# A change to a kernel

A Trainium2 kernel in raw Bass. Each change is traced through the code before it is run; then its result is given, and at the end why.

## The inputs

From the reference program:

~~~python
D_MODEL = 1024
BATCH = 1
SEQ = 1024
DEPTH = 1
CHUNK = 64
N_META = 16
SSD_PAD = (-N_META) % CHUNK
D_MIX = 2 * D_MODEL
D_A = D_MIX // 4
D_B = D_MIX // 2
D_C = D_MIX // 4
CONV_A_K = 3
SSM_HEAD_DIM = 64
SSM_HEADS = D_B // SSM_HEAD_DIM
SSM_GROUPS = 2
SSM_HPG = SSM_HEADS // SSM_GROUPS
SSM_STATE = 128
SSM_CONV_K = 4
CONF_K = 31
NORM_EPS = 1e-6
LN_EPS = 1e-5
IN_SIZES = [D_A, D_A, D_A, D_A,
            D_B, D_B, SSM_GROUPS * SSM_STATE, SSM_GROUPS * SSM_STATE, SSM_HEADS,
            D_C, D_C, D_C]
N_IN = int(sum(IN_SIZES))
IN_SPLITS = [int(v) for v in np.cumsum(IN_SIZES)[:-1]]
kernel_name = "hybrid_conv_ssd_conformer_trunk"
_drawn_inputs = setup_inputs
def setup_inputs(seed: int = 0) -> dict:
    key = jax.random.key(seed)
    ks = jax.random.split(key, 20)
    f32 = jnp.float32
    x = jax.random.normal(ks[0], (BATCH, SEQ, D_MODEL), f32)
    meta = jax.random.normal(ks[1], (N_META, D_MODEL), f32)
    pre_g = 1.0 + 0.05 * jax.random.normal(ks[2], (DEPTH, D_MODEL), f32)
    post_g = 1.0 + 0.05 * jax.random.normal(ks[3], (DEPTH, D_MODEL), f32)
    w_in = jax.random.normal(ks[4], (DEPTH, D_MODEL, N_IN), f32) * D_MODEL ** -0.5
    w_out = jax.random.normal(ks[5], (DEPTH, D_MIX, D_MODEL), f32) * D_MIX ** -0.5
    conv_a_w = jax.random.normal(ks[6], (DEPTH, CONV_A_K, D_A), f32) * CONV_A_K ** -0.5
    n_xbc = D_B + 2 * SSM_GROUPS * SSM_STATE
    ssm_conv_w = jax.random.normal(ks[7], (DEPTH, SSM_CONV_K, n_xbc), f32) * SSM_CONV_K ** -0.5
    ssm_conv_b = 0.02 * jax.random.normal(ks[8], (DEPTH, n_xbc), f32)
    dt0 = jnp.exp(jax.random.uniform(ks[9], (DEPTH, SSM_HEADS), f32, math.log(1e-3), math.log(1e-1)))
    dt_bias = dt0 + jnp.log(-jnp.expm1(-dt0))
    a_log = jnp.log(jax.random.uniform(ks[10], (DEPTH, SSM_HEADS), f32, 1.0, 16.0))
    d_skip = 1.0 + 0.1 * jax.random.normal(ks[11], (DEPTH, SSM_HEADS), f32)
    ssm_norm_g = 1.0 + 0.05 * jax.random.normal(ks[12], (DEPTH, D_B), f32)
    conf_conv_w = jax.random.normal(ks[13], (DEPTH, CONF_K, D_C), f32) * CONF_K ** -0.5
    conf_conv_b = 0.02 * jax.random.normal(ks[14], (DEPTH, D_C), f32)
    conf_ln_g = 1.0 + 0.05 * jax.random.normal(ks[15], (DEPTH, D_C), f32)
    conf_ln_b = 0.02 * jax.random.normal(ks[16], (DEPTH, D_C), f32)
    return {"x": x, "meta": meta, "pre_g": pre_g, "post_g": post_g, "w_in": w_in, "w_out": w_out,
            "conv_a_w": conv_a_w, "ssm_conv_w": ssm_conv_w, "ssm_conv_b": ssm_conv_b,
            "dt_bias": dt_bias, "a_log": a_log, "d_skip": d_skip, "ssm_norm_g": ssm_norm_g,
            "conf_conv_w": conf_conv_w, "conf_conv_b": conf_conv_b,
            "conf_ln_g": conf_ln_g, "conf_ln_b": conf_ln_b}
def setup_inputs(seed=0):
    import zlib
    import numpy as np
    out = dict(_drawn_inputs(seed))
    spreads = {}
    factors = {'ssm_conv_b': 3.322,
     'conf_conv_b': 8.0,
     'conf_ln_g': 5.828,
     'conf_ln_b': 27.045,
     'ssm_norm_g': 3.367}
    for name, (base, spread) in spreads.items():
        noise = np.random.default_rng([zlib.crc32(name.encode()), seed]).standard_normal(out[name].shape)
        drawn = base * np.exp(spread * noise) if base else spread * noise
        out[name] = __import__('jax').numpy.asarray(drawn.astype(out[name].dtype))
    for name, factor in factors.items():
        out[name] = (out[name] * factor).astype(out[name].dtype)
    return out
~~~

## The kernel

This version passes the check below. Parts that the changes do not touch are left out, as marked.

~~~python
from contextlib import ExitStack
import concourse.bass as bass
from concourse import mybir
ALU = mybir.AluOpType
ACT = mybir.ActivationFunctionType
F32 = mybir.dt.float32
F32R = mybir.dt.float32r
P = 128
D = 1024
META = 16
SEQ = 1024
L = META + SEQ
KD = D // P
TOK = SEQ // P
D_A = D_C = 512
D_B = 1024
N_A, N_B, N_C = D_A // P, D_B // P, D_C // P
N_Y = N_A + N_B + N_C
HEADS, HD = 16, 64
GROUPS = 2
HPG = HEADS // GROUPS
GT = N_B // GROUPS
KA, KS, KC = 3, 4, 31
HALF = 512
NORM_EPS, LN_EPS = 1e-6, 1e-5
FULL = [(0, 348), (348, 346), (694, 346)]
REAL = [(META, HALF), (META + HALF, HALF)]
CREDIT = 1
class Phase:
    def __init__(self, before, rounds, slots, chunks, banks=None):
        self.rounds, self.slots, self.chunks = rounds, slots, chunks
        self.tile0 = before.tile0 + before.rounds * len(before.slots) if before else 0
        self.chunk0 = before.chunk0 + before.rounds * before.per_round if before else 0
# ... lines 34 to 36 left out
    def tile(self, i, p):
        return self.tile0 + i * len(self.slots) + p
    def chunk(self, i, q):
        return self.chunk0 + i * self.per_round + q
    def first(self, p):
        return sum(map(len, self.chunks[:p]))
# ... lines 43 to 45 left out
PH_FIRST = Phase(None, 1, [0, 1, 2], [FULL] * 3)
PH_XC = Phase(PH_FIRST, 3, [0, 1, 2, 0, 1], [FULL] * 5)
PH_X3 = Phase(PH_XC, 1, [0, 1, 2], [FULL] * 3)
PH_AS = Phase(PH_X3, 4, [0, 1, 0, 1], [FULL, FULL, REAL, REAL], [0, 1, 2, 0, 1, 2, 0, 1, 2, 3])
# ... lines 50 to 52 left out
BY_TOKEN = (6, 7)
# ... lines 54 to 56 left out
PRM = {}
# ... lines 58 to 60 left out
    PRM[_name] = (sum(n for _, n in PRM.values()), _n)
N_PRM = sum(n for _, n in PRM.values())
def hybrid_mixer_kernel(nc, xT, x, w_tiles, params, post_g, acum_dram, out):
    ctx = ExitStack()
    BASE = 288
    def at(name, offset, shape, dtype=F32):
        return nc.alloc_sbuf_tensor_at(name, shape, dtype, offset=4 * (BASE + offset))
    h_hi = at("h_hi", 0, [P, KD, L], F32R)
# ... lines 69 to 76 stand in the diff
    lo_a = at("lo_a", YA, [P, N_A, SEQ], F32R)
    lo_b = at("lo_b", XBC, [P, N_B, L], F32R)
    lo_c = at("lo_c", YC, [P, N_C, SEQ], F32R)
# ... lines 80 to 82 left out
    w_raw = at("w_raw", o, [P, 3, 1024])
    w_lo = at("w_lo", o, [P, 3, 1024], F32R)
    w_hi = at("w_hi", o + 3072, [P, 3, 1024], F32R)
# ... lines 86 to 92 stand in the diff
                        ("credits", [P, 16])]:
        n = 1
        for s in shape[1:]:
# ... lines 96 to 98 left out
    ones_d, ones_c, ones, tri, ident, mask4 = (small[n] for n in ("ones_d", "ones_c", "ones", "tri", "ident", "mask4"))
    prm, cur_ssm, cur_conf, cur_a = (small[n] for n in ("prm", "cur_ssm", "cur_conf", "cur_a"))
    dts, cur_dt, a_neg, dt_dec, r_b, ssq, ssq0, r_out, r_in, r_c, credits = (
        small[n] for n in ("dts", "cur_dt", "a_neg", "dt_dec", "r_b", "ssq", "ssq0", "r_out", "r_in", "r_c", "credits"))
    W = o
    x_in = at("x_in", KD * L, [P, KD, L])
# ... lines 105 to 121 stand in the diff
    ea = at("ea", W + 4096, [P, N_B, P])
    xd = [at("xd0", W + 5120, [P, HPG, HD]), at("xd1", W + 8368, [P, HPG, HD])]
    xdd = [at("xdd0", W + 5632, [P, HPG, HD]), at("xdd1", W + 8880, [P, HPG, HD])]
# ... lines 125 to 127 left out
    ytmp = at("ytmp", W + 9392, [P, GT, P])
# ... lines 129 to 131 left out
    sqs = at("sqs", W + 3072, [P, SEQ])
    csq = at("csq", W + 4096, [P, N_C, SEQ])
    diag_c = at("diag_c", W + 8192, [P, TOK, P])
# ... lines 135 to 144 stand in the diff
        return ctx.enter_context(nc.semaphore(name))
    prm_in, w_in = sem("prm_in"), [sem(f"w_in{s}") for s in range(3)]
    xch_in = [sem(f"xch_in{n}") for n in range(3)]
    consts = sem("consts")
    sq_done, stat_done, sd_done, diag_done, rbc_done, hn_done, hhi_done, h_ready = map(
        sem, ("sq_done", "stat_done", "sd_done", "diag_done", "rbc_done", "hn_done", "hhi_done", "h_ready"))
    whi_done, wlo_done = sem("whi_done"), sem("wlo_done")
    in_done, in_evac = sem("in_done"), sem("in_evac")
    dve_step = sem("dve_step")
    dtT_done, dt_abs, dt_act, sp_abs, dt_den, dt_ready = map(
# ... lines 155 to 161 stand in the diff
    turn_done, bcb_done, xd_done, m_done, scan_done, y_done, st_done = map(
        sem, ("turn_done", "bcb_done", "xd_done", "m_done", "scan_done", "y_done", "st_done"))
    au_done, aconv_done, ab_done, ya_done = map(sem, ("au_done", "aconv_done", "ab_done", "ya_done"))
    cmean_done, cmid_done, csq_done, cvar_done, csd_done, cdiag_done, crbc_done, cnorm_done, csilu_done, yc_done = map(
        sem, ("cmean_done", "cmid_done", "csq_done", "cvar_done", "csd_done", "cdiag_done", "crbc_done",
              "cnorm_done", "csilu_done", "yc_done"))
    zb_done, sqs_done, bms_done, bsd_done, rb_done = map(sem, ("zb_done", "sqs_done", "bms_done", "bsd_done", "rb_done"))
    yhi_done, ylo_done, out_done, pass_done, part_done, sum_done = map(
        sem, ("yhi_done", "ylo_done", "out_done", "pass_done", "part_done", "sum_done"))
    ssq_done, ssq0_done, osd_done, x_tm_in, pg_in, scaled_done, fin_done, saved = (
        sem("ssq_done"), sem("ssq0_done"), sem("osd_done"), [sem("x_tm_in0"), sem("x_tm_in1")], sem("pg_in"),
# ... lines 173 to 191 left out
    def _(eng):
        def load_w(slot, tile):
            src = w_tiles[tile] if isinstance(tile, int) else w_tiles[bass.ds(tile, 1)].rearrange("o p n -> p (o n)")
# ... lines 195 to 200 left out
        def next_w(ph, i, p):
            eng.wait_ge(in_done, ph.chunk(i, ph.first(p)))
            last = p + 1 == len(ph.slots)
# ... lines 204 to 212 left out
        eng.dma_start(acum_dram, acum_rows[:]).then_inc(rows_saved, 16)
        eng.wait_ge(rows_saved, 16)
        eng.wait_ge(scan_done, CREDIT)
        def load_decays(m):
            for g in range(GROUPS):
# ... lines 218 to 223 stand in the diff
                eng.dma_start(ea[HD * h:HD * (h + 1)], src.partition_broadcast(HD)).then_inc(ea_in, 16)
        with eng.Fori(0, PH_AS.rounds) as j:
            load_decays(j * 2)
# ... lines 227 to 275 left out
        eng.affine_select(out=ident[:], in_=ident[:], compare_op=ALU.not_equal, fill=1.0, base=0,
                          pattern=[[-1, P]], channel_multiplier=1).then_inc(consts, 1)
        eng.affine_select(out=tri[:], in_=tri[:], compare_op=ALU.is_ge, fill=0.0, base=0,
                          pattern=[[1, P]], channel_multiplier=-1).then_inc(consts, 1)
        eng.affine_select(out=mask4[:, 2:4, :], in_=mask4[:, 2:4, :], compare_op=ALU.is_ge, fill=0.0, base=0,
                          pattern=[[0, 2], [1, P]], channel_multiplier=-1).then_inc(consts, 1)
    @block.scalar
    def _(eng):
# ... lines 284 to 287 left out
        def split_next(ph, i, p):
            if p + 1 < len(ph.slots):
                split_w(ph.slots[p + 1], ph.loads(i, p + 1))
            else:
                split_w(0, ph.loads0[0] + (i + 1) * ph.slots.count(0) + 1)
        def evac(ph, i, q, dst, func=ACT.Copy, rows=P, bias=0.0):
            p = next(p for p in range(len(ph.slots) - 1, -1, -1) if q >= ph.first(p))
            a, w = ph.chunks[p][q - ph.first(p)]
            eng.wait_ge(in_done, ph.chunk(i, q) + 1)
            act(dst, ps[0:rows, ph.banks[q], 0:w], func, bias=bias).then_inc(in_evac, 1)
# ... lines 298 to 303 left out
        def rms(n):
            eng.wait_ge(stat_done, n + 1)
            act(r_in[:, 3 * n:3 * n + 3], ps[:, bO, 3 * n:3 * n + 3], ACT.Sqrt, bias=prm_col("norm_eps")).then_inc(sd_done, 1)
        def head_in(n):
            a, w = FULL[n]
            eng.wait_ge(hn_done, n + 1)
            act(h_hi[:, :, a:a + w], x_in[:, :, a:a + w], ACT.Copy).then_inc(hhi_done, 1)
        def first_out(n):
            a, w = FULL[n]
# ... lines 313 to 319 stand in the diff
        split_w(0, 1)
        rms(0)
        squares(1)
# ... lines 323 to 333 left out
        split_w(0, 2)
        eng.wait_ge(dt_abs, 1)
        act(sp[1][:], sp[0][:], ACT.Abs).then_inc(sp_abs, 1)
# ... lines 337 to 386 stand in the diff
                    act(e[g][:], e[g][:], ACT.Exp).then_inc(exp_done, 1)
            def exp_off(m):
# ... lines 389 to 395 stand in the diff
                a, w = FULL[q]
                lo, s = max(a, META - PAD_A), META - PAD_A
                eng.wait_ge(in_done, ph.chunk(j, q) + 1)
                act(t1[:, lo - s:a + w - s], ps[:, ph.banks[q], lo - a:w], ACT.Copy).then_inc(in_evac, 1)
                if q == 1:
                    exps(m)
            exp_off(m)
            split_next(ph, j, 1)
            eng.wait_ge(ab_done, CREDIT + j)
# ... lines 405 to 412 stand in the diff
                a, w = REAL[q]
                evac(ph, j, 6 + q, t2[:, a:a + w])
                if q == 0:
# ... lines 416 to 499 left out
    def _(eng):
        mm = eng.matmul
# ... lines 502 to 509 left out
        def chunk(ph, i, p, q, bank, a, w):
            if q == ph.first(p):
                eng.wait_ge(wlo_done, ph.tile(i, p) + 1)
            eng.wait_ge(in_evac, ph.chunk(i, q) - 2)
            products(ph.slots[p], bank, a, w)
        def tile(ph, i, p, between=()):
            for n, (a, w) in enumerate(ph.chunks[p]):
                q = ph.first(p) + n
                chunk(ph, i, p, q, ph.banks[q], a, w)
                if n < len(between) and between[n]:
                    between[n]()
        eng.wait_ge(consts, 10)
        def stats(n):
            eng.wait_ge(sq_done, n + 1)
            for c, a in enumerate(stat_tokens(*FULL[n])):
                for k in range(KD):
                    last = mm(ps[:, bO, 3 * n + c:3 * n + c + 1], sq_in[:, k, a:a + P], ones_d[:, 0:1],
                              start=(k == 0), stop=(k == KD - 1))
            last.then_inc(stat_done, 1)
        def spread(n):
            eng.wait_ge(diag_done, n + 1)
            for c, a in enumerate(stat_tokens(0, FULL[n][1])):
                last = mm(ps[:, 4 + n, a:a + P], ones[:], diag_in[:, c, :], start=True, stop=True)
            last.then_inc(rbc_done, 1)
        def first(n, p):
            eng.wait_ge(h_ready, n + 1)
            if n == 0:
                eng.wait_ge(wlo_done, p + 1)
            else:
                eng.wait_ge(in_evac, 3 * n + p - 2)
            products(p, p, *FULL[n])
# ... lines 541 to 552 left out
        eng.wait_ge(in_evac, 8)
        eng.transpose(ps[0:META, bO, 0:HEADS], dt_cm[:, 0:META], ident[0:HEADS, 0:HEADS])
        for m in range(TOK):
            last = eng.transpose(ps[:, bO, HEADS * (m + 1):HEADS * (m + 2)], dt_cm[:, META + m * P:META + (m + 1) * P],
                                 ident[0:HEADS, 0:HEADS])
        last.then_inc(dtT_done, 1)
# ... lines 559 to 597 stand in the diff
                last.then_inc(turn_done, 1)
            def scan(m, g):
                eng.wait_ge(m_done, m * GROUPS + g + 1)
                eng.wait_ge(y_done, CREDIT + m * GROUPS + g)
# ... lines 602 to 604 left out
                if g == 0:
                    eng.wait_ge(bcb_done, m + 1)
                eng.wait_ge(st_done, m * GROUPS + g + 1)
                for t in range(GT):
                    mm(ps[:, bO, P * t:P * (t + 1)],
                       state[:, HPG * g + 2 * t:HPG * g + 2 * t + 2, :].rearrange("p h d -> p (h d)"),
                       bc_st[:, 2 + g, :], start=True, stop=True)
# ... lines 612 to 622 stand in the diff
            for n in range(N_C):
                last = mm(ps[:, bX + h, :], ones_c[:], y_c[:, n, HALF * h:HALF * (h + 1)], start=(n == 0), stop=(n == N_C - 1))
        last.then_inc(cmean_done, 1)
        tile(PH_Z0, 0, 0)
        tile(PH_Z0, 0, 1)
        eng.wait_ge(csq_done, N_C)
        for t in range(TOK):
            for n in range(N_C):
                last = mm(ps[:, bX, t:t + 1], csq[:, n, P * t:P * (t + 1)], ones_c[:, 0:1], start=(n == 0), stop=(n == N_C - 1))
        last.then_inc(cvar_done, 1)
        tile(PH_Z0, 0, 2)
        eng.wait_ge(cdiag_done, 1)
        for h in range(2):
            last = mm(ps[:, bY + h, :], ones[:], diag_c[:, 4 * h:4 * h + 4, :].rearrange("p t l -> p (t l)"), start=True, stop=True)
# ... lines 637 to 641 left out
        for t in range(TOK):
            last = mm(ps[:, bX, t:t + 1], sqs[:, P * t:P * (t + 1)], ones_d[:, 0:1], start=True, stop=True)
# ... lines 644 to 646 left out
        with eng.Fori(0, 2) as h:
# ... lines 648 to 654 left out
            for n in range(BY_TOKEN[0]):
                eng.wait_ge(wlo_done, PH_OUT.tile(h, n) + 1)
                for kk in range(2):
                    opens, closes = (n, kk) in ((0, 0), (4, 0)), (n, kk) == (3, 1)
                    eng.wait_ge(ylo_done, 2 * n + kk + 1)
                    for t in range(TOK):
# ... lines 661 to 667 left out
                        last = out_products(n, kk, t, opens, closes)
# ... lines 669 to 674 left out
            for t in range(TOK):
                for n in BY_TOKEN:
                    for kk in range(2):
                        last = out_products(n, kk, t, closes=(n, kk) == (BY_TOKEN[1], 1))
                last.then_inc(pass_done, 1)
    @block.vector
    def _(eng):
        class Steps:
            def __init__(self):
                self.done, self.i, self.per, self.n = 0, None, 0, 0
            def enter(self, i, per):
                self.done, self.i, self.per, self.n = self.done + self.n, i, per, 0
# ... lines 687 to 707 stand in the diff
            eng.wait_ge(sd_done, n + 1)
            step(eng.reciprocal(r, r))
            if n:
                eng.wait_ge(rbc_done, n)
            after()
            eng.tensor_tensor(diag_in[:], ident[:].unsqueeze(1).broadcast_to([P, 3, P]),
                              r.unsqueeze(2).broadcast_to([P, 3, P]), ALU.mult).then_inc(diag_done, 1)
        def normal(n):
            a, w = FULL[n]
            eng.wait_ge(rbc_done, n + 1)
            for k in range(KD):
                last = eng.scalar_tensor_tensor(x_in[:, k, a:a + w], x_in[:, k, a:a + w], prm_col("pre_g", k), ps[:, 4 + n, 0:w],
# ... lines 720 to 734 left out
        rest_w(1, 1)
        rest_w(2, 2)
        rest_in(1)
# ... lines 738 to 753 stand in the diff
        eng.tensor_copy(sp[0][:, HEADS:NDT], ps[:, bO, HEADS:NDT]).then_inc(dt_abs, 1)
        eng.wait_ge(dt_abs, 1)
        after()
# ... lines 757 to 773 left out
        dt_all = dts[:, 0].rearrange("p c h -> p (c h)")
        step(eng.scalar_tensor_tensor(dt_all, sp[3][:], 2.0, sp[5][:], ALU.mult, ALU.add))
        after()
# ... lines 777 to 838 stand in the diff
        step(eng.tensor_copy(flat[3], ps[:, bX, 256:256 + NDT]))
# ... lines 840 to 863 stand in the diff
            m = j * 2
            def segs(m, g):
                eng.wait_ge(e_in[g], m * 16 + 16)
                for h in range(HPG):
                    ins = eng.tensor_scalar(e[g][:, h, :], e[g][:, h, :], cur_dt[:, 1, HPG * g + h:HPG * g + h + 1], 0.0,
                                            ALU.subtract, ALU.min)
# ... lines 870 to 878 stand in the diff
                eng.wait_ge(xd_done, CREDIT + m * GROUPS + g + 1)
                step(eng.tensor_tensor(xdd[g][:], xd[g][:], cur_dt[:, 2, hs].unsqueeze(2).broadcast_to([P, HPG, HD]), ALU.mult))
                eng.wait_ge(exp_done, m * GROUPS + g + 1)
                eng.wait_ge(bcb_done, m + 1)
                eng.tensor_tensor(e[g][:], e[g][:], b_cb[:, 2 + g, :].unsqueeze(1).broadcast_to([P, HPG, P]), ALU.mult).then_inc(m_done, 1)
            def current(m):
                eng.wait_ge(st_done, m * GROUPS + 1)
                step(eng.tensor_copy(cur_dt[:], dts[:, :, bass.ds(m + 1, 1), :].rearrange("p a o h -> p a (o h)")))
                after()
            def finish(m, g):
                eng.wait_ge(scan_done, CREDIT + m * GROUPS + g + 1)
# ... lines 890 to 895 left out
                step(eng.tensor_tensor(ytmp[:], ytmp[:], ps[:, bY, :].rearrange("p (t l) -> p t l", t=GT), ALU.add))
                eng.tensor_tensor(st, st, ps[:, bS, :].rearrange("p (h d) -> p h d", d=HD), ALU.add).then_inc(st_done, 1)
# ... lines 898 to 918 stand in the diff
            s = META - PAD_A
# ... lines 920 to 925 stand in the diff
            step(eng.tensor_scalar(ya, t1[:, 0:SEQ], cur_a[:, 0:1], None, ALU.mult))
            after()
            step(eng.scalar_tensor_tensor(ya, t1[:, 1:1 + SEQ], cur_a[:, 1:2], ya, ALU.mult, ALU.add))
            after()
            eng.scalar_tensor_tensor(ya, t1[:, 2:2 + SEQ], cur_a[:, 2:3], ya, ALU.mult, ALU.add).then_inc(aconv_done, 1)
            rest_next(ph, j, 3)
            eng.wait_ge(in_evac, ph.chunk(j, 8))
            eng.wait_ge(aconv_done, j + 1)
            eng.tensor_tensor(ya, ya, t2[:, META:L], ALU.mult).then_inc(ab_done, 1)
            finish(m + 1, 0)
            finish(m + 1, 1)
            eng.wait_ge(in_evac, ph.chunk(j, 10))
# ... lines 938 to 1055 left out
        at, n = PRM[name]
# ... lines 1057 to 1063 left out
    at = PRM["gain"][0] + N_A
# ... lines 1065 to 1080 left out
~~~

## The check

Each version is built for the chip and then run in the instruction-level simulator with its race detector on. The run must end, and the outputs must be finite and agree with the reference within bounds. A version can fail by a data race, a semaphore race, a deadlock, NaN or inf, wrong values, a read of memory that it has not written, or a refusal by the build. The simulator fills memory that was never written with NaN and refuses most reads of bytes that still belong to an earlier tile.

## Change 1, to the kernel above

~~~diff
--- before.py
+++ after.py
@@ -69,8 +69,14 @@
     h_lo = at("h_lo", KD * L, [P, KD, L], F32R)
     y_hi = at("y_hi", 0, [P, N_Y, SEQ], F32R)
     o = 2 * KD * L
-    YA, XBC = o, o + N_A * SEQ
+    PAD_C = KC - 1 - META
+    U_STRIDE = (PAD_C + L + 7) // 8 * 8
+    U_BEFORE = 3 * U_STRIDE - 3 * SEQ
+    U = o
+    YA = U + U_BEFORE
+    XBC = U + 4 * U_STRIDE
     YC = XBC + 12 * L
+    u4 = at("u4", U, [P, 4 * U_STRIDE])
     y_a = at("y_a", YA, [P, N_A, SEQ])
     xbc = at("xbc", XBC, [P, 12, L])
     y_c = at("y_c", YC, [P, N_C, SEQ])
@@ -86,7 +92,7 @@
     o += 6144
     small = {}
     for name, shape in [("ones_d", [P, P]), ("ones_c", [P, P]), ("ones", [P, P]), ("tri", [P, P]), ("ident", [P, P]),
-                        ("mask4", [P, 4, P]), ("prm", [P, N_PRM]), ("cur_ssm", [P, 8]), ("cur_conf", [P, KC + 1]),
+                        ("mask4", [P, 4, P]), ("prm", [P, N_PRM]), ("cur_ssm", [P, 3 * (KS + 1)]), ("cur_conf", [P, KC + 1]),
                         ("cur_a", [P, 4]), ("dts", [P, 4, TOK + 1, HEADS]), ("cur_dt", [P, 4, HEADS]),
                         ("a_neg", [P, HEADS]), ("dt_dec", [P, HEADS]), ("r_b", [P, TOK]), ("ssq", [P, 2 * TOK]),
                         ("ssq0", [P, TOK]), ("r_out", [P, TOK]), ("r_in", [P, 9]), ("r_c", [P, TOK]),
@@ -105,17 +111,16 @@
     sq_in = at("sq_in", 0, [P, KD, L])
     diag_in = at("diag_in", W + 8384, [P, 3, P])
     dt_cm = at("dt_cm", W + 9088, [HEADS, L])
-    acum_rows = at("acum_rows", W, [HEADS, SEQ])
+    acum_rows = at("acum_rows", W + 8368, [HEADS, SEQ])
     NDT = (TOK + 1) * HEADS
     sp = [at(f"sp{n}", W + 10144 + NDT * n, [P, NDT]) for n in range(6)]
-    xr = [at(f"xr{b}", W + 1048 * b, [P, KS - 1 + L]) for b in range(2)]
-    acc = [at(f"acc{b}", W + 2096 + 1040 * b, [P, L]) for b in range(2)]
-    PAD_C = KC - 1 - META
-    UC = [W + 4176, W + 8368]
-    uc2 = at("uc", UC[0], [P, UC[1] - UC[0] + PAD_C + L])
-    sg = at("sg", W + 5232, [P, L])
+    xr = [at(f"xr{b}", W + 1048 * b, [P, KS - 1 + L]) for b in range(3)]
+    acc = [at(f"acc{b}", W + 3144 + 1040 * b, [P, L]) for b in range(3)]
+    sg = at("sg", W + 6272, [P, L])
+    odd = at("odd", W + 7312, [P, SEQ])
+    b_meta = at("b_meta", W + 6272, [META, GROUPS, P])
+    xdt0 = at("xdt0", W + 7312, [META, HEADS, HD])
     e = [at(f"e{g}", W + 1024 * g, [P, HPG, P]) for g in range(2)]
-    xdt0 = at("xdt0", W + 1024, [META, HEADS, HD])
     xs_st = at("xs_st", W + 2048, [P, N_B, P])
     bc_st = at("bc_st", W + 3072, [P, 4, P])
     b_cb = at("b_cb", W + 3584, [P, 4, P])
@@ -135,10 +140,10 @@
     ob = at("ob", W, [P, TOK, D])
     branches = [at(f"branches{b}", W + 8192 + 512 * b, [P, HALF]) for b in range(2)]
     junk = at("junk", W + 9216, [P, HALF])
-    pg = at("pg", W + 10240, [P, D])
+    pg = at("pg", W + 9728, [P, D])
     x_tm = at("x_tm", N_A * SEQ, [P, TOK, D])
     ps = ctx.enter_context(nc.psum_tensor("ps", [P, 8, HALF], F32))
-    bX, bS, bY, bO = 4, 5, 6, 7
+    bB, bX, bS, bY, bO = 3, 4, 5, 6, 7
     def prm_col(name, j=0, n=1):
         return prm[:, PRM[name][0] + j:PRM[name][0] + j + n]
     def sem(name):
@@ -155,7 +160,7 @@
         sem, ("dtT_done", "dt_abs", "dt_act", "sp_abs", "dt_den", "dt_ready"))
     cum_done, cum_copied, diff_done, dec_done, cumT_done, rows_ready, rows_saved = map(
         sem, ("cum_done", "cum_copied", "diff_done", "dec_done", "cumT_done", "rows_ready", "rows_saved"))
-    metaT_done, meta_ready = map(sem, ("metaT_done", "meta_ready"))
+    meta_ready = sem("meta_ready")
     ssm_conv, ssm_silu, u_done, conf_done = map(sem, ("ssm_conv", "ssm_silu", "u_done", "conf_done"))
     e_in, ea_in = [sem("e_in0"), sem("e_in1")], sem("ea_in")
     staged, seg_done, exp_done, ea_exp = map(sem, ("staged", "seg_done", "exp_done", "ea_exp"))
@@ -218,6 +223,7 @@
                 eng.wait_ge(scan_done, CREDIT + m * GROUPS)
                 src = acum_dram[HPG * g:HPG * (g + 1), bass.ds(m * P, P)]
                 eng.dma_start(e[g][:], src.partition_broadcast(P)).then_inc(e_in[g], 16)
+            eng.wait_ge(ssm_silu, CREDIT + 12)
             eng.wait_ge(y_done, CREDIT + m * GROUPS)
             for h in range(2):
                 src = acum_dram[h:HEADS:2, bass.ds(m * P, P)]
@@ -313,7 +319,7 @@
             for p, (dst, func, rows, bias) in enumerate([
                     (sg[:, a:a + w], ACT.Sigmoid, P, 0.0),
                     (dt_cm[:, a:a + w], ACT.Identity, HEADS, prm[0:HEADS, PRM["dt_bias"][0]:PRM["dt_bias"][0] + 1]),
-                    (uc2[:, PAD_C + a:PAD_C + a + w], ACT.Copy, P, 0.0)]):
+                    (u4[:, PAD_C + a:PAD_C + a + w], ACT.Copy, P, 0.0)]):
                 eng.wait_ge(in_done, 3 * n + p + 1)
                 act(dst, ps[0:rows, p, 0:w], func, bias=bias).then_inc(in_evac, 1)
         squares(0)
@@ -337,50 +343,47 @@
         eng.wait_ge(sp_abs, 1)
         act(sp[2][:], sp[1][:], ACT.Exp, scale=-1.0).then_inc(dt_act, 1)
         act(a_neg[:], prm_col("a_log", 0, HEADS), ACT.Exp).then_inc(dt_act, 1)
-        def gate_tile(ph, i, p, n):
-            split_next(ph, i, p)
-            eng.wait_ge(u_done, n)
+        def ssm_tile(ph, i, r, n, between=None):
+            split_next(ph, i, n)
+            eng.wait_ge(ssm_conv, CREDIT + 3 * r)
             for q, (a, w) in enumerate(FULL):
-                evac(ph, i, ph.first(p) + q, sg[:, a:a + w], ACT.Sigmoid)
-        def value_tile(ph, i, p, n, where):
-            split_next(ph, i, p)
-            for q, (a, w) in enumerate(FULL):
-                evac(ph, i, ph.first(p) + q, uc2[:, bass.ds(where + (PAD_C + a), w)])
-        def ssm_tile(ph, i, r, n):
-            split_next(ph, i, n)
-            eng.wait_ge(ssm_conv, CREDIT + 3 * r + (1 if n == 2 else 0))
-            for q, (a, w) in enumerate(FULL):
-                evac(ph, i, 3 * n + q, xr[n % 2][:, KS - 1 + a:KS - 1 + a + w])
+                evac(ph, i, 3 * n + q, xr[n][:, KS - 1 + a:KS - 1 + a + w])
+                if q == 0 and between:
+                    between()
         def ssm_act(r, n):
             eng.wait_ge(ssm_conv, CREDIT + 3 * r + n + 1)
-            act(xbc[:, bass.ds(3 * r + n, 1), :].rearrange("p o l -> p (o l)"), acc[n % 2][:], ACT.Silu).then_inc(ssm_silu, 1)
+            act(xbc[:, bass.ds(3 * r + n, 1), :].rearrange("p o l -> p (o l)"), acc[n][:], ACT.Silu).then_inc(ssm_silu, 1)
         with eng.Fori(0, PH_XC.rounds) as i:
-            ssm_tile(PH_XC, i, i, 0)
-            ssm_tile(PH_XC, i, i, 1)
-            ssm_act(i, 0)
-            ssm_tile(PH_XC, i, i, 2)
+            ph = PH_XC
+            ssm_tile(ph, i, i, 0)
+            ssm_tile(ph, i, i, 1)
+            ssm_tile(ph, i, i, 2, lambda: ssm_act(i, 0))
             ssm_act(i, 1)
-            gate_tile(PH_XC, i, 3, i + 1)
-            ssm_act(i, 2)
-            eng.wait_ge(conf_done, CREDIT + i)
-            value_tile(PH_XC, i, 4, i + 1, ((i + 1) % 2) * (UC[1] - UC[0]))
+            split_next(ph, i, 3)
+            eng.wait_ge(u_done, i + 1)
+            for q, (a, w) in enumerate(FULL):
+                evac(ph, i, 9 + q, sg[:, a:a + w], ACT.Sigmoid)
+            split_next(ph, i, 4)
+            for q, (a, w) in enumerate(FULL):
+                evac(ph, i, 12 + q, u4[:, bass.ds((i + 1) * U_STRIDE + (PAD_C + a), w)])
+                if q == 0:
+                    ssm_act(i, 2)
         ssm_tile(PH_X3, 0, 3, 0)
-        ssm_tile(PH_X3, 0, 3, 1)
-        ssm_act(3, 0)
-        ssm_tile(PH_X3, 0, 3, 2)
-        ssm_act(3, 1)
-        ssm_act(3, 2)
         eng.wait_ge(diff_done, 1)
         act(dts[:, 2], dts[:, 2], ACT.Exp).then_inc(dec_done, 1)
         act(dts[:, 3], dts[:, 3], ACT.Exp).then_inc(dec_done, 1)
+        ssm_tile(PH_X3, 0, 3, 1, lambda: ssm_act(3, 0))
+        ssm_tile(PH_X3, 0, 3, 2, lambda: ssm_act(3, 1))
+        ssm_act(3, 2)
         eng.wait_ge(ssm_silu, CREDIT + 12)
         with eng.Fori(0, PH_AS.rounds) as j:
             ph = PH_AS
-            def stage(m):
+            def stage_x(m):
+                eng.wait_ge(turn_done, CREDIT + m * GROUPS)
+                act(xs_st[:], xbc[:, 0:N_B, bass.ds(m * P + META, P)], ACT.Copy).then_inc(staged, 1)
+            def stage_bc(m):
                 eng.wait_ge(scan_done, CREDIT + m * GROUPS)
-                eng.wait_ge(y_done, CREDIT + m * GROUPS)
                 act(bc_st[:], xbc[:, N_B:12, bass.ds(m * P + META, P)], ACT.Copy).then_inc(staged, 1)
-                act(xs_st[:], xbc[:, 0:N_B, bass.ds(m * P + META, P)], ACT.Copy).then_inc(staged, 1)
             def exps(m):
                 for g in range(GROUPS):
                     eng.wait_ge(seg_done, m * GROUPS + g + 1)
@@ -389,7 +392,8 @@
                 eng.wait_ge(ea_in, (m + 1) * 32)
                 act(ea[:], ea[:], ACT.Exp).then_inc(ea_exp, 1)
             m = j * 2
-            stage(m)
+            stage_x(m)
+            stage_bc(m)
             split_next(ph, j, 0)
             eng.wait_ge(ya_done, CREDIT + j)
             for q in range(3):
@@ -405,8 +409,10 @@
             for q in range(3):
                 a, w = FULL[q]
                 evac(ph, j, 3 + q, t2[:, a:a + w])
+                if q == 0:
+                    stage_x(m + 1)
                 if q == 1:
-                    stage(m + 1)
+                    stage_bc(m + 1)
             split_next(ph, j, 2)
             eng.wait_ge(au_done, j + 1)
             for q in range(2):
@@ -559,39 +565,44 @@
         with eng.Fori(0, PH_XC.rounds) as i:
             for p in range(5):
                 tile(PH_XC, i, p)
-        for p in range(3):
-            tile(PH_X3, 0, p)
-        eng.wait_ge(dt_ready, 1)
-        mm(ps[:, bX, 0:NDT], tri[:], sp[3][:], start=True, stop=True)
-        mm(ps[:, bX, 256:256 + NDT], ones[:], sp[3][:], start=True, stop=True).then_inc(cum_done, 1)
-        eng.wait_ge(ssm_silu, CREDIT + 12)
-        for g in range(GROUPS):
-            eng.transpose(ps[0:META, bO, P * g:P * (g + 1)], xbc[:, N_B + g, 0:META], ident[:])
-        for t in range(GT):
-            last = eng.transpose(ps[0:META, 3, P * t:P * (t + 1)], xbc[:, t, 0:META], ident[:])
-        eng.wait_ge(cum_copied, 1)
-        for m in range(TOK):
-            last = eng.transpose(ps[0:HEADS, bS + m // 4, P * (m % 4):P * (m % 4 + 1)], dts[:, 1, m + 1, :], ident[:])
-        last.then_inc(cumT_done, 1)
-        eng.wait_ge(diff_done, 1)
-        for t in range(GT):
-            last = eng.transpose(ps[0:META, bX, P * t:P * (t + 1)], xbc[:, GT + t, 0:META], ident[:])
-        last.then_inc(metaT_done, 1)
-        eng.wait_ge(meta_ready, 1)
+        def cumulate():
+            eng.wait_ge(dt_ready, 1)
+            mm(ps[:, bX, 0:NDT], tri[:], sp[3][:], start=True, stop=True)
+            mm(ps[:, bX, 256:256 + NDT], ones[:], sp[3][:], start=True, stop=True).then_inc(cum_done, 1)
+        def turn_cumulated():
+            eng.wait_ge(cum_copied, 1)
+            for m in range(TOK):
+                last = eng.transpose(ps[0:HEADS, bS + m // 4, P * (m % 4):P * (m % 4 + 1)], dts[:, 1, m + 1, :], ident[:])
+            last.then_inc(cumT_done, 1)
+        def turn_meta():
+            eng.wait_ge(ssm_silu, CREDIT + N_B + GROUPS)
+            eng.wait_ge(diff_done, 1)
+            for g in range(GROUPS):
+                eng.transpose(ps[0:META, bO, P * g:P * (g + 1)], xbc[:, N_B + g, 0:META], ident[:])
+            for t in range(N_B):
+                last = eng.transpose(ps[0:META, bB + t // GT, P * (t % GT):P * (t % GT + 1)], xbc[:, t, 0:META], ident[:])
+            last.then_inc(turn_done, 1)
+        tile(PH_X3, 0, 0, [cumulate, turn_cumulated])
+        tile(PH_X3, 0, 1)
+        tile(PH_X3, 0, 2, [turn_meta])
+        eng.wait_ge(meta_ready, 1 + GROUPS)
         eng.wait_ge(rows_ready, 1)
         for g in range(GROUPS):
-            last = mm(ps[:, bS + g, :], b_cb[0:META, g, :], xdt0[:, HPG * g:HPG * (g + 1), :].rearrange("p h d -> p (h d)"),
+            last = mm(ps[:, bS + g, :], b_meta[:, g, :], xdt0[:, HPG * g:HPG * (g + 1), :].rearrange("p h d -> p (h d)"),
                       start=True, stop=True)
         last.then_inc(scan_done, 1)
         with eng.Fori(0, PH_AS.rounds) as j:
-            def turn(m, g):
+            def turn(m, g, first=False):
                 if g == 0:
                     eng.wait_ge(staged, 2 * m + 2)
-                    eng.wait_ge(st_done, m * GROUPS + 1)
+                    if first:
+                        eng.wait_ge(in_evac, PH_AS.chunk(j, 0))
+                    else:
+                        eng.wait_ge(bcb_done, m)
                     for b in range(GROUPS):
-                        eng.transpose(ps[:, bS, P * b:P * (b + 1)], bc_st[:, b, :], ident[:])
+                        eng.transpose(ps[:, bB, P * b:P * (b + 1)], bc_st[:, b, :], ident[:])
                     for b in range(GROUPS):
-                        last = mm(ps[:, bS, P * (2 + b):P * (3 + b)], bc_st[:, b, :], bc_st[:, 2 + b, :], start=True, stop=True)
+                        mm(ps[:, bB, P * (2 + b):P * (3 + b)], bc_st[:, b, :], bc_st[:, 2 + b, :], start=True, stop=True)
                 eng.wait_ge(xd_done, CREDIT + m * GROUPS + g)
                 for t in range(GT):
                     last = eng.transpose(ps[:, bX, P * t:P * (t + 1)], xs_st[:, GT * g + t, :], ident[:])
@@ -612,11 +623,11 @@
                 mm(ps[:, bS, :], b_cb[:, g, :], xdd[g][:].rearrange("p h d -> p (h d)"),
                    start=True, stop=True).then_inc(scan_done, 1)
             m = j * 2
-            tile(PH_AS, j, 0, [lambda: turn(m, 0), lambda: turn(m, 1), None])
+            tile(PH_AS, j, 0, [lambda: turn(m, 0, True), lambda: turn(m, 1), None])
             tile(PH_AS, j, 1, [lambda: scan(m, 0), lambda: scan(m, 1), lambda: turn(m + 1, 0)])
             tile(PH_AS, j, 2, [lambda: turn(m + 1, 1), None])
             tile(PH_AS, j, 3, [lambda: scan(m + 1, 0), lambda: scan(m + 1, 1)])
-        eng.wait_ge(conf_done, CREDIT + N_C)
+        eng.wait_ge(conf_done, 3 + PH_AS.rounds)
         eng.wait_ge(st_done, 2 * TOK + 1)
         eng.wait_ge(y_done, CREDIT + 2 * TOK)
         for h in range(2):
@@ -687,21 +698,21 @@
             def leave(self, rounds):
                 assert self.n == self.per, (self.n, self.per)
                 self.done, self.i, self.n = self.done + rounds * self.per, None, 0
-            def value(self):
-                v = self.done + self.n
+            def value(self, n=None):
+                v = self.done + (self.n if n is None else n)
                 return v if self.i is None else self.i * self.per + v
         steps = Steps()
         def step(ins):
             ins.then_inc(dve_step, 1)
             steps.n += 1
-        def after():
-            eng.wait_ge(dve_step, steps.value())
+        def after(n=None):
+            eng.wait_ge(dve_step, steps.value(n))
         def rest_w(slot, tile):
             eng.wait_ge(whi_done, tile + 1)
             eng.tensor_tensor(w_lo[:, slot, :], w_raw[:, slot, :], w_hi[:, slot, :].bitcast(F32), ALU.subtract).then_inc(wlo_done, 1)
         def rest_next(ph, i, p):
             rest_w(ph.slots[p + 1] if p + 1 < len(ph.slots) else 0, ph.tile(i, p + 1))
-        for n, s in enumerate((y_done, xd_done, ssm_conv, conf_done, ya_done, ab_done, zb_done, sum_done)):
+        for n, s in enumerate((y_done, xd_done, ssm_conv, ya_done, ab_done, zb_done, sum_done)):
             eng.memset(credits[:, n:n + 1], 0.0).then_inc(s, 1)
         def inverse(n):
             r = r_in[:, 3 * n:3 * n + 3]
@@ -738,16 +749,17 @@
         inverse(2)
         normal(2)
         rest_in(2)
-        for b in range(2):
+        for b in range(3):
             step(eng.memset(xr[b][:, 0:KS - 1], 0.0))
-            step(eng.memset(uc2[:, UC[b] - UC[0]:UC[b] - UC[0] + PAD_C], 0.0))
-        def gated(evacuated, n, buf):
+        for n in range(N_C):
+            step(eng.memset(u4[:, U_STRIDE * n:U_STRIDE * n + PAD_C], 0.0))
+        def gated(evacuated, n):
             eng.wait_ge(in_evac, evacuated)
-            u = uc2[:, bass.ds(buf + PAD_C, L)]
+            u = u4[:, bass.ds(n * U_STRIDE + PAD_C, L)]
             eng.tensor_tensor(u, u, sg[:], ALU.mult).then_inc(u_done, 1)
             eng.wait_ge(u_done, n + 1)
         rest_w(0, PH_XC.tile0)
-        gated(PH_XC.chunk0, 0, 0)
+        gated(PH_XC.chunk0, 0)
         eng.wait_ge(dtT_done, 1)
         eng.wait_ge(consts, 10)
         step(eng.tensor_copy(sp[0][0:META, 0:HEADS], ps[0:META, bO, 0:HEADS]))
@@ -777,62 +789,85 @@
         eng.wait_ge(dt_act, 2)
         eng.scalar_tensor_tensor(sp[3][:].rearrange("p (c h) -> p c h", h=HEADS), dts[:, 0], -1.0,
                                  a_neg[:].unsqueeze(1).broadcast_to([P, TOK + 1, HEADS]), ALU.mult, ALU.mult).then_inc(dt_ready, 1)
-        def conf_start(r):
-            step(eng.tensor_copy(cur_conf[:], prm[:, bass.ds(r * (KC + 1) + PRM["conf_w"][0], KC + 1)]))
-        def conf_taps(r, k0, k1):
-            dst = y_c[:, bass.ds(r, 1), :].rearrange("p o l -> p (o l)")
-            buf = (r % 2) * (UC[1] - UC[0])
-            for k in range(k0, k1):
-                src = uc2[:, bass.ds(buf + k, SEQ)]
-                after()
-                if k == 0:
-                    step(eng.tensor_scalar(dst, src, cur_conf[:, 0:1], cur_conf[:, KC:KC + 1], ALU.mult, ALU.add))
-                elif k < KC - 1:
-                    step(eng.scalar_tensor_tensor(dst, src, cur_conf[:, k:k + 1], dst, ALU.mult, ALU.add))
-                else:
-                    eng.scalar_tensor_tensor(dst, src, cur_conf[:, k:k + 1], dst, ALU.mult, ALU.add).then_inc(conf_done, 1)
-        def ssm_taps(ph, i, r, n):
-            step(eng.tensor_copy(cur_ssm[:, 0:KS + 1], prm[:, bass.ds(r * (3 * (KS + 1)) + (PRM["ssm_w"][0] + n * (KS + 1)), KS + 1)]))
+        XC_TAPS = 28
+        AS_TAPS = (KC - 3) // PH_AS.rounds
+        conf_at = [0, 0, 0, 0]
+        def conf_tap(i, k, conf_w):
+            dst = odd[:] if k % 2 else y_c[:, bass.ds(i, 1), :].rearrange("p o l -> p (o l)")
+            src = u4[:, bass.ds(i * U_STRIDE + k, SEQ)]
+            after(conf_at[k % 2])
+            if k == 0:
+                step(eng.tensor_scalar(dst, src, conf_w[:, 0:1], conf_w[:, KC:KC + 1], ALU.mult, ALU.add))
+            elif k == 1:
+                step(eng.tensor_scalar(dst, src, conf_w[:, 1:2], None, ALU.mult))
+            else:
+                step(eng.scalar_tensor_tensor(dst, src, conf_w[:, k:k + 1], dst, ALU.mult, ALU.add))
+            conf_at[k % 2] = steps.n
+        def late_tap(r, k):
+            w = prm_col("conf_w", r * (KC + 1), KC + 1)
+            dst, src = y_c[:, r, :], u4[:, U_STRIDE * r + k:U_STRIDE * r + k + SEQ]
+            after(conf_at[r])
+            if k == 0:
+                ins = eng.tensor_scalar(dst, src, w[:, 0:1], w[:, KC:KC + 1], ALU.mult, ALU.add)
+            else:
+                ins = eng.scalar_tensor_tensor(dst, src, w[:, k:k + 1], dst, ALU.mult, ALU.add)
+            if k == KC - 1:
+                ins.then_inc(conf_done, 1)
+            else:
+                step(ins)
+                conf_at[r] = steps.n
+        ssm_at = [0]
+        def ssm_start(ph, i, r, n):
             eng.wait_ge(in_evac, ph.chunk(i, 3 * n + 3))
-            eng.wait_ge(ssm_silu, CREDIT + 3 * r + (1 if n == 2 else 0))
-            src, dst = xr[n % 2], acc[n % 2][:]
-            after()
-            step(eng.tensor_scalar(dst, src[:, 0:L], cur_ssm[:, 0:1], cur_ssm[:, KS:KS + 1], ALU.mult, ALU.add))
-            for k in range(1, KS - 1):
-                after()
-                step(eng.scalar_tensor_tensor(dst, src[:, k:k + L], cur_ssm[:, k:k + 1], dst, ALU.mult, ALU.add))
-            after()
-            eng.scalar_tensor_tensor(dst, src[:, KS - 1:KS - 1 + L], cur_ssm[:, KS - 1:KS], dst, ALU.mult, ALU.add).then_inc(ssm_conv, 1)
-        XC_STEPS = 1 + (KC - 1) + 3 * KS
+            eng.wait_ge(ssm_silu, CREDIT + 3 * r)
+        def ssm_tap(n, k, ssm_w):
+            dst, src, w = acc[n][:], xr[n][:, k:k + L], ssm_w[:, n * (KS + 1):(n + 1) * (KS + 1)]
+            after(ssm_at[0])
+            if k == 0:
+                step(eng.tensor_scalar(dst, src, w[:, 0:1], w[:, KS:KS + 1], ALU.mult, ALU.add))
+            elif k < KS - 1:
+                step(eng.scalar_tensor_tensor(dst, src, w[:, k:k + 1], dst, ALU.mult, ALU.add))
+            else:
+                eng.scalar_tensor_tensor(dst, src, w[:, k:k + 1], dst, ALU.mult, ALU.add).then_inc(ssm_conv, 1)
+            ssm_at[0] = steps.n
+        XC_STEPS = 3 + XC_TAPS + 3 * (KS - 1)
         with eng.Fori(0, PH_XC.rounds) as i:
             steps.enter(i, XC_STEPS)
             ph = PH_XC
+            step(eng.tensor_copy(cur_conf[:], prm[:, bass.ds(i * (KC + 1) + PRM["conf_w"][0], KC + 1)]))
+            eng.wait_ge(ssm_conv, CREDIT + 3 * i)
+            step(eng.tensor_copy(cur_ssm[:], prm[:, bass.ds(i * (3 * (KS + 1)) + PRM["ssm_w"][0], 3 * (KS + 1))]))
+            conf_at[0:2] = [steps.n, steps.n]
+            ssm_at[0] = steps.n
+            for k in range(0, 3):
+                conf_tap(i, k, cur_conf)
             rest_next(ph, i, 0)
-            conf_start(i)
-            conf_taps(i, 0, 8)
-            rest_next(ph, i, 1)
-            ssm_taps(ph, i, i, 0)
-            conf_taps(i, 8, 15)
-            rest_next(ph, i, 2)
-            ssm_taps(ph, i, i, 1)
-            conf_taps(i, 15, 22)
-            rest_next(ph, i, 3)
-            ssm_taps(ph, i, i, 2)
-            conf_taps(i, 22, KC)
+            for k in range(3, 8):
+                conf_tap(i, k, cur_conf)
+            for n in range(3):
+                ssm_start(ph, i, i, n)
+                for k in range(KS):
+                    ssm_tap(n, k, cur_ssm)
+                    conf_tap(i, 8 + KS * n + k, cur_conf)
+                    if k == 1:
+                        rest_next(ph, i, n + 1)
+            for k in range(20, 24):
+                conf_tap(i, k, cur_conf)
             rest_next(ph, i, 4)
-            gated(ph.chunk(i, 15), i + 1, ((i + 1) % 2) * (UC[1] - UC[0]))
+            for k in range(24, XC_TAPS):
+                conf_tap(i, k, cur_conf)
+            after()
+            yc = y_c[:, bass.ds(i, 1), :].rearrange("p o l -> p (o l)")
+            step(eng.tensor_tensor(yc, yc, odd[:], ALU.add))
+            gated(ph.chunk(i, 15), i + 1)
         steps.leave(PH_XC.rounds)
+        conf_at[:], ssm_at[0] = [steps.n] * N_C, steps.n
+        ssm_w = prm_col("ssm_w", 9 * (KS + 1), 3 * (KS + 1))
         ph = PH_X3
+        for k in range(2):
+            late_tap(3, k)
+            late_tap(k, XC_TAPS)
         rest_next(ph, 0, 0)
-        conf_start(3)
-        conf_taps(3, 0, 8)
-        rest_next(ph, 0, 1)
-        ssm_taps(ph, 0, 3, 0)
-        conf_taps(3, 8, 15)
-        rest_next(ph, 0, 2)
-        ssm_taps(ph, 0, 3, 1)
-        conf_taps(3, 15, 19)
-        ssm_taps(ph, 0, 3, 2)
         eng.wait_ge(cum_done, 1)
         flat = [dts[:, n].rearrange("p c h -> p (c h)") for n in range(4)]
         eng.tensor_copy(flat[1], ps[:, bX, 0:NDT]).then_inc(cum_copied, 1)
@@ -840,24 +875,37 @@
         eng.wait_ge(cum_copied, 1)
         after()
         eng.tensor_tensor(flat[2], flat[3], flat[1], ALU.subtract).then_inc(diff_done, 1)
+        late_tap(3, 2)
+        late_tap(2, XC_TAPS)
         eng.wait_ge(cumT_done, 1)
         eng.tensor_copy(acum_rows[:], ps[0:HEADS, bS:bS + 2, :].rearrange("p b c -> p (b c)")).then_inc(rows_ready, 1)
         eng.wait_ge(dec_done, 2)
         step(eng.tensor_tensor(dt_dec[0:META, :], dts[0:META, 0, 0, :], dts[0:META, 2, 0, :], ALU.mult))
-        eng.wait_ge(metaT_done, 1)
-        step(eng.tensor_copy(b_cb[0:META, 0:2, :].rearrange("p g n -> p (g n)"), ps[0:META, bO, 0:2 * P]))
-        after()
-        for g, b in enumerate((3, bX)):
-            ins = eng.tensor_tensor(xdt0[:, HPG * g:HPG * (g + 1), :], ps[0:META, b, :].rearrange("p (h d) -> p h d", d=HD),
-                                    dt_dec[0:META, HPG * g:HPG * (g + 1)].unsqueeze(2).broadcast_to([META, HPG, HD]), ALU.mult)
-            if g:
-                ins.then_inc(meta_ready, 1)
-            else:
-                step(ins)
+        ssm_start(ph, 0, 3, 0)
+        for k in range(KS):
+            ssm_tap(0, k, ssm_w)
+            if k < 3:
+                late_tap(k, XC_TAPS + 1)
+            if k == 1:
+                rest_next(ph, 0, 1)
+        ssm_start(ph, 0, 3, 1)
+        for k in range(KS):
+            ssm_tap(1, k, ssm_w)
+            if k < 3:
+                late_tap(k, XC_TAPS + 2)
+        eng.wait_ge(turn_done, CREDIT)
+        eng.tensor_copy(b_meta[:].rearrange("p g n -> p (g n)"), ps[0:META, bO, 0:2 * P]).then_inc(meta_ready, 1)
+        for g in range(GROUPS):
+            eng.tensor_tensor(xdt0[:, HPG * g:HPG * (g + 1), :], ps[0:META, bB + g, :].rearrange("p (h d) -> p h d", d=HD),
+                              dt_dec[0:META, HPG * g:HPG * (g + 1)].unsqueeze(2).broadcast_to([META, HPG, HD]),
+                              ALU.mult).then_inc(meta_ready, 1)
+        rest_next(ph, 0, 2)
+        ssm_start(ph, 0, 3, 2)
+        for k in range(KS):
+            ssm_tap(2, k, ssm_w)
         eng.wait_ge(scan_done, CREDIT)
         eng.tensor_copy(state[:].rearrange("p h d -> p (h d)"), banks(bS, 2)).then_inc(st_done, 1)
-        conf_taps(3, 19, KC)
-        AS_STEPS = 2 * (1 + GROUPS * (1 + 3)) + 1 + (KA - 1)
+        AS_STEPS = 2 * (1 + GROUPS * (1 + 3)) + 1 + (KA - 1) + 1 + (AS_TAPS - 1)
         with eng.Fori(0, PH_AS.rounds) as j:
             steps.enter(j, AS_STEPS)
             ph = PH_AS
@@ -870,9 +918,9 @@
                 ins.then_inc(seg_done, 1)
             def prepare(m, g):
                 if g == 0:
-                    eng.wait_ge(turn_done, m * GROUPS + 1)
-                    eng.tensor_tensor(b_cb[:], ps[:, bS, :].rearrange("p (a c) -> p a c", a=4), mask4[:], ALU.mult).then_inc(bcb_done, 1)
-                eng.wait_ge(turn_done, m * GROUPS + g + 1)
+                    eng.wait_ge(turn_done, CREDIT + m * GROUPS + 1)
+                    eng.tensor_tensor(b_cb[:], ps[:, bB, :].rearrange("p (a c) -> p a c", a=4), mask4[:], ALU.mult).then_inc(bcb_done, 1)
+                eng.wait_ge(turn_done, CREDIT + m * GROUPS + g + 1)
                 hs = slice(HPG * g, HPG * (g + 1))
                 eng.tensor_tensor(xd[g][:], ps[:, bX, :].rearrange("p (h d) -> p h d", d=HD),
                                   cur_dt[:, 0, hs].unsqueeze(2).broadcast_to([P, HPG, HD]), ALU.mult).then_inc(xd_done, 1)
@@ -898,21 +946,38 @@
                 after()
                 for t in range(GT):
                     dst = xbc[:, GT * g + t, bass.ds(m * P + META, P)]
-                    ins = eng.scalar_tensor_tensor(dst, xs_st[:, GT * g + t, :], prm_col("d_skip", GT * g + t), ytmp[:, t, :],
+                    ins = eng.scalar_tensor_tensor(dst, dst, prm_col("d_skip", GT * g + t), ytmp[:, t, :],
                                                    ALU.mult, ALU.add)
                 ins.then_inc(y_done, 1)
+            def last_conf(k0, k1):
+                dst = y_c[:, 3, :]
+                for k in range(k0, k1):
+                    if k == 0:
+                        step(eng.tensor_copy(cur_conf[:, 0:AS_TAPS], prm[:, bass.ds(j * AS_TAPS + (PRM["conf_w"][0] + 3 * (KC + 1) + 3), AS_TAPS)]))
+                        eng.wait_ge(conf_done, j + 3)
+                        conf_at[3] = steps.n
+                    after(conf_at[3])
+                    ins = eng.scalar_tensor_tensor(dst, u4[:, bass.ds(j * AS_TAPS + (3 * U_STRIDE + 3 + k), SEQ)],
+                                                   cur_conf[:, k:k + 1], dst, ALU.mult, ALU.add)
+                    if k == AS_TAPS - 1:
+                        ins.then_inc(conf_done, 1)
+                    else:
+                        step(ins)
+                        conf_at[3] = steps.n
             current(m)
             segs(m, 0)
             segs(m, 1)
             rest_next(ph, j, 0)
             prepare(m, 0)
             prepare(m, 1)
+            last_conf(0, 2)
             rest_next(ph, j, 1)
             finish(m, 0)
             finish(m, 1)
             current(m + 1)
             segs(m + 1, 0)
             segs(m + 1, 1)
+            last_conf(2, 4)
             rest_next(ph, j, 2)
             step(eng.tensor_copy(cur_a[:, 0:KA], prm[:, bass.ds(j * KA + PRM["conv_a"][0], KA)]))
             eng.wait_ge(in_evac, ph.chunk(j, 6))
@@ -920,6 +985,7 @@
             eng.tensor_tensor(t1[:, 0:PAD_A + SEQ], t1[:, 0:PAD_A + SEQ], t2[:, s:L], ALU.mult).then_inc(au_done, 1)
             prepare(m + 1, 0)
             prepare(m + 1, 1)
+            last_conf(4, AS_TAPS)
             ya = y_a[:, bass.ds(j, 1), :].rearrange("p o l -> p (o l)")
             eng.wait_ge(au_done, j + 1)
             after()
~~~

### Trace

1. Hunks, in diff order:
- Layout: `u4` at U; YA, XBC and YC move.
- `cur_ssm` grows from 8 to 15 words.
- `acum_rows` to W+8368; three `xr`, three `acc`; `sg` moves; `odd` and `b_meta` are new; `xdt0` moves.
- `pg` to W+9728; `bB`=3. `metaT_done` is gone.
- DMA: `ssm_silu` wait before `ea`.
- Scalar: values go to `u4`; tiles are reordered; `stage` is split.
- PE: cumulation and meta transposes sit inside PH_X3; `turn` uses bB; the final `conf_done` count changes.
- Vector: `after(n)`, two conformer accumulators, late taps, `last_conf`, in-place d_skip, no `conf_done` credit.

2. Layout. PAD_C=14, U_STRIDE=1061//8*8=1056, U_BEFORE=3168-3072=96. U=16640, YA=16736, XBC=20864 (was 20736), YC=33344. `u4` ends at 20864 and `y_a` at 20832, so both stop at XBC. A row needs 14+1040=1054 of 1056 words. W rises by 128+8=136 words. The largest printed end was `pg` at old W+11264. Now it is `sp[5]` at W+10144+864=11008, which is old W+11144. The printed top falls by 120 words (480 bytes). The absolute total needs N_PRM and omitted lines.

3. Does `y_a` destroy `u4` data still needed? Rows 0 to 2 are last read by `late_tap`, before PH_AS. Row 3 starts at 19808. `y_a` row 2 is 18784..19808, exactly short of it. `y_a` row 3 covers it, but only at j=3, after `last_conf(4, AS_TAPS)` on the same engine. The last tap reads 19838..20862, and the next vector data instruction writes 19808 on; `after()` does not count that tap. This is write after read on VectorE. The Trainium skill states strict FIFO and that the next op does not start until the pipe empties; its same-engine warning concerns read after write. No stale value can result, though the detector's view of this adjacency is a small residual.

4. XC dependencies. XC_STEPS=3+28+9=40. Counted: two copies, 28 taps, nine counted ssm taps, one final add. That is 40, so `leave` holds. `conf_at` starts at 2, covering the copies and all earlier rounds. Even taps chain through `y_c`, odd ones through `odd`, and each waits its own predecessor's count. The last add follows a bare `after()`. Within one convolution, `ssm_at` includes the preceding ssm tap. Pads are memset as steps before the loop, so tap 0 reads written bytes.

5. XC progress for i=0. Scalar tile 0 starts with its split, so vector `rest_next(ph,i,0)` is met. Conv 0 waits for three evacuations, and `rest_next(…,1)` needs the split at scalar tile 1's start. Scalar tile 2 pauses after chunk 6 for conv 0, which needs only tile 0. Conv 2 waits for in_evac at chunk 9, reached after that pause. The split at p=3 follows `ssm_act(i,1)`, matching vector n=2, k=1. `ssm_act(i,2)` follows chunk 12, when vector is past its needs. i=1 is alike; i=2 puts values in row 3. Reuse of `xr` waits `ssm_conv` 1+3r; reuse of `acc` waits `ssm_silu` 1+3r. No cycle.

6. PH_X3. `cumulate` writes bank 4 after `dt_ready`; `turn_cumulated` waits `cum_copied`, which vector reaches after `rest_next(ph,0,0)`, satisfied by scalar tile 0's split. Scalar's `diff_done` wait needs no later PE tile. `turn_meta` waits `ssm_silu` 11: credit 1, nine acts from XC, plus `ssm_act(3,0)`. That covers xbc 0..9, all it reads. `diff_done` frees bank 4; bank 3 had no printed earlier user. It runs after chunk 6, with w_lo from `rest_next(ph,0,1)`. Vector waits for it only after conv 1, so `ssm_act(3,1)` is free. `meta_ready` reaches 1+2=3, as waited. `dt_dec` is covered: `ssm_tap(0,1)` waits a count beyond its step.

7. Overlays after PH_X3:
- `b_meta` sits on `sg`, last read in `gated(…,3)`, same engine and waited. `xdt0` sits on `odd`, whose add is covered by later counts.
- `acum_rows` 8368..9392 overlaps `dt_cm`, finished by `dtT_done`. `xd1`/`xdd1` take that place after `e_in`, whose DMA follows `rows_saved`.
- `e` 0..2048 overlaps `xr0`, `xr1`. `scan_done` 1 follows `meta_ready`, which vector raises after both convolutions. `xr2` starts at 2096, clear.
- `ea` 4096..5120 overlaps `acc0`, `acc1`; the new `ssm_silu` 13 wait closes it.
- `xs_st`, `bc_st` overlap `xr` and `acc`; scalar waits `ssm_silu` 13 first.
- The placements of `t1`, `t2` and `state` are left out. The t1 evacuation waits for in_done of an AS chunk, which PE issues after the meta matmuls; matmuls complete in program order.
- The line that loads `pg` is left out, so its guard cannot be read.

8. Bank 3. PH_AS chunk 9 also uses it. Does `turn(m,0,True)` overwrite an unread chunk? It waits in_evac at `PH_AS.chunk(j, 0)`, every chunk of earlier rounds. The middle turn passes m+1 and waits `bcb_done` m+1, meaning the first product was copied. Chunk 9 follows `scan(m+1,0)`, which waits `bcb_done` m+2. At j=0 the meta reads end at `meta_ready` 3. So bank 3 is serialized throughout.

9. Staging. `turn_done` is 1 after meta and 1+2m before turn m. `stage_x(m)` waits exactly 1+2m, so transposes of `xs_st` are over, and `finish` no longer reads it. `stage_bc` waits `scan_done` 1+2m. At j=0, `stage_x(1)` wants `turn_done` 3, given after chunk 1; `stage_bc(1)` wants `scan_done` 3, given after chunk 4 without needing chunk 5's evacuation. `turn(1,0)` wants `staged` 4 after chunk 5. At j=3, m=6, the pattern is the same. In-place `dst` has the value staging copied; staging of m+1 reads other columns.

10. Late taps. Rows 0..2 get taps 28, 29, 30, so `conf_done` is 3. Row 3 gets 0, 1, 2. AS_TAPS=28//4=7; j=0 does taps 3..9, j=1 10..16, j=3 24..30. Weights start at `conf_w`+96+3+7j, sources at 3168+3+7j+k, ending at 4222 of 4224. Round j waits j+3; the end is 7, equal to `3 + PH_AS.rounds`. AS_STEPS adds 1+6, matching one copy and six counted taps. With the credit removed, no printed wait expects the extra one.

11. PSUM accumulators. bS no longer receives turn products; `scan` still waits `st_done` before bS, and bX reuse waits `xd_done`. Each turn product is a one-shot write to separate columns with start set, so cleared bits lose no partial sum.

12. Weighing. No certain fault appears. The riskiest new access is bank 3, shared by chunk 9 and `turn`; `eng.wait_ge(in_evac, PH_AS.chunk(j, 0))` closes it. Residual doubt lies in the unprinted addresses, the guard on `pg`, and the adjacent row-3 overwrite. The change is expected to pass.

Verdict before the run: it passes the check (chance of passing: 80 in 100).

### Result

The version failed with a data race.

~~~text
RaceCondition: Single-core race (core 0)
WRITE(y_a_53) without proper synchronization with prior op READ(u4_52) which is DVE instruction #626, but this WRITE is only synchronized with DVE instructions through #625.
Prior Instruction I-4324 : DVE TensorScalarPtr out=[dt.float32@y_c_55_set+3072:[[4096, 128], [1, 1024]]] in=[dt.float32@u4_52_set:R[DVE_tmp_4329][[4224, 128], [1, 1024]], dt.float32@cur_conf_72_set+6:[[32, 128], [1, 1]], dt.float32@y_c_55_set+3072:[[4096, 128], [1, 1024]]] op0=AluOpType.mult reverse0=False op1=AluOpType.add reverse1=False apply_transpose=False is_tensor_scalar_addr=False is_scalar_tensor_tensor=True is_tensor_tensor_scan=False negate_second_output=False  update:S[conf_done]++1
Current Instruction I-4341 : DVE TensorScalarPtr out=[dt.float32@y_a_53_set:R[DVE_tmp_4339][[4096, 128], [1, 1024]]] in=[dt.float32@t1_116_set:[[1034, 128], [1, 1024]], dt.float32@cur_a_73_set:[[4, 128], [1, 1]]] op0=AluOpType.mult reverse0=False op1=AluOpType.bypass reverse1=False apply_transpose=False is_tensor_scalar_addr=False is_scalar_tensor_tensor=False is_tensor_tensor_scan=False negate_second_output=False  update:S[dve_step]++1
~~~

## Trying a fix

Step 3 found this overlap and wrongly left it to queue order. The last tap reads `u4_52` as DVE #626 and raises only `conf_done`; `after()` before the WRITE of `y_a_53` covers #625. The repair waits for that tap's own count, 4+j, before `ya` is written.

~~~diff
--- before.py
+++ after.py
@@ -990,4 +990,5 @@
             eng.wait_ge(au_done, j + 1)
             after()
+            eng.wait_ge(conf_done, j + (3 + 1))
             step(eng.tensor_scalar(ya, t1[:, 0:SEQ], cur_a[:, 0:1], None, ALU.mult))
             after()
~~~

Late taps raise `conf_done` to 3, and round j makes it 4+j before the new wait, so all four rounds can proceed and the last read of `u4` is finished. The wait consumes nothing and changes neither AS_STEPS nor another count. The final count stays 7. Remaining risk lies after this point: `pg` at W+9728 now overlaps `ytmp`, which ends at W+9904, and the guard on its load is left out. That guard likely already follows the mixer phase. Chance of passing: 82 in 100.

The patched version passed the check.

The run confirms that the wait for `conf_done` at 4+j cures the reported race and that no later fault fails this check; the patched version was not run on a chip. The wait is needed for the overlap only at j=3; in rounds 0 to 2 it orders a read and a write that share no bytes. It could also stand directly after the call `last_conf(4, AS_TAPS)`, but not at the end of the function's body: the first two calls do not issue the tap that raises `conf_done`, so a wait there would never be met. The forecast guessed at the left-out guard on `pg`.

## Why change 1 failed

The rule comes from the message: a DVE write over bytes that an earlier DVE instruction reads needs a wait that covers that read, or an explicit drain; queue order does not count. In the kernel before the change these `ya` lines were safe because `uc2` lay in the W area, apart from `y_a`.

Whether a chip is harmed is unclear. The Trainium skill calls VectorE's queue strict FIFO, but says that an op which is not held starts earlier. The stale case it measures is read after write.

The trace in hindsight. Step 3 found this very pair with the right addresses, and even noted that "`after()` does not count that tap". It then closed it on "the next op does not start until the pipe empties". The Trainium skill's VectorE page qualifies that sentence: a next op that is not held starts earlier. All operands here start in the same quadrant, so by its model nothing holds the `ya` write. The step left the detector's view of engine order as only a small residual. The code gave reason to weigh it more: `eng.wait_ge(conf_done, j + 3)` and `gated`'s own `u_done` wait guard same-engine accesses.

Step 3 also closed rows 0 to 2 on "before PH_AS". One line that orders them is `eng.wait_ge(conf_done, j + 3)` in `last_conf`, met at j=0 before the first `ya` write. Step 12 left the row-3 overwrite as residual doubt and named bank 3 as the riskiest access. The patched version passed with the layout and the final `conf_done` of 7 unchanged.

To carry over. When a change lays one buffer over another and the last reader signals a different semaphore from the one that the next writer's `after()` counts, check that a wait that covers the reader stands before the write, even when both instructions run on VectorE. It can be a wait on that other semaphore, or on a count that a later compute instruction of the reader's engine raises.
